# A change to a kernel

A Trainium2 kernel in raw Bass. Each change is traced through the code before it is run; then its result is given, and at the end why.

## The inputs

From the reference program:

~~~python
D_MODEL = 1024
BATCH = 1
SEQ = 256
DEPTH = 1
D_MIX = 1024
HG_HEADS = 4
HG_KDIM = 128
HG_VDIM = 128
HG_WIDTH = HG_HEADS * HG_VDIM
HG_CHUNK = 64
SW_HEADS = 4
SW_HDIM = 64
SW_WIDTH = SW_HEADS * SW_HDIM
SW_PATTERNS = ((128, 1), (512, 4), (2048, 16))
SW_BLOCK = 128
RK_HEADS = 4
RK_HDIM = 64
RK_WIDTH = RK_HEADS * RK_HDIM
RK_DECAY_LORA = 64
RK_AAA_LORA = 64
RK_MV_LORA = 32
RK_GATE_LORA = 128
RK_GN_EPS = 64e-5
HG_IN = 4 * HG_WIDTH
SW_IN = 3 * SW_WIDTH
RK_IN = 3 * RK_WIDTH + RK_DECAY_LORA + RK_AAA_LORA + RK_GATE_LORA
N_IN = HG_IN + SW_IN + RK_IN
D_FF = 2816
CONV_W = 3
PLE_DIM = 256
NORM_EPS = 1e-6
MEM_LEN = 256
EPS = 1e-6
NEG_INF = -1e30
CONV_WIDTH = 512
CONV_KERNEL = 31
NSA_HEADS = 8
HEAD_DIM = 64
NSA_WIDTH = NSA_HEADS * HEAD_DIM
NSA_KV_GROUPS = 2
HEADS_PER_GROUP = NSA_HEADS // NSA_KV_GROUPS
KV_WIDTH = NSA_KV_GROUPS * HEAD_DIM
MIX_WIDTH = CONV_WIDTH + NSA_WIDTH
ROT_DIM = HEAD_DIM // 4
ROPE_THETA = 500000.0
CMP_BLOCK = 32
CMP_STRIDE = 16
def setup_inputs(seed=0):
    out = dict(first_inputs(seed))
    for name, value in second_inputs(seed + 1).items():
        if name != "x":
            out[name + "_2"] = value
    return out
def setup_inputs(seed=0):
    import zlib
    import numpy as np
    out = dict(_drawn_inputs(seed))
    spreads = {}
    factors = {'norm_mix_g': 3.71,
     'norm_ffn_g': 4.109,
     'norm_ple_g': 8.0,
     'final_norm_g': 2.787,
     'hgrn_gnorm_g': 7.196,
     'rwkv_w2': 8.0,
     'rwkv_a0': 4.623,
     'rwkv_a2': 5.119,
     'rwkv_k_k': 6.656,
     'rwkv_k_a': 4.307,
     'rwkv_ln_w': 8.0,
     'rwkv_ln_b': 8.0,
     'ffn_conv_b': 4.439,
     'mix_norm_g_2': 5.917,
     'conv_dw_b_2': 3.35,
     'conv_ln_g_2': 6.249,
     'conv_ln_b_2': 7.512,
     'cmp_pos_2': 8.0,
     'cmp_b1_2': 8.0,
     'cmp_b2_2': 8.0,
     'mem_q_norm_g_2': 8.0,
     'mem_kv_norm_g_2': 8.0,
     'peer_norm_g_2': 8.0,
     'peer_w_q_2': 4.173,
     'peer_sub_keys_2': 4.145,
     'peer_u_2': 4.582,
     'peer_v_2': 4.157,
     'final_norm_g_2': 2.823}
    for name, (base, spread) in spreads.items():
        noise = np.random.default_rng([zlib.crc32(name.encode()), seed]).standard_normal(out[name].shape)
        drawn = base * np.exp(spread * noise) if base else spread * noise
        out[name] = jnp.asarray(drawn.astype(out[name].dtype))
    for name, factor in factors.items():
        out[name] = (out[name] * factor).astype(out[name].dtype)
    return out
~~~

## The kernel

This version passes the check below. Parts that the changes do not touch are left out, as marked.

~~~python
import concourse.bass as bass
import numpy as np
from concourse import mybir
from contextlib import ExitStack
F32 = mybir.dt.float32
F32R = mybir.dt.float32r
I32 = mybir.dt.int32
U32 = mybir.dt.uint32
ALU = mybir.AluOpType
ACT = mybir.ActivationFunctionType
AX = mybir.AxisListType
P = 128
T = 256
TT = T // P
D = 1024
KD = D // P
CW = 512
# ... lines 18 to 29 left out
CONV_K, CONV_T = 31, 4
# ... lines 31 to 42 left out
EARLY = EARLY_SELECT + EARLY_GATES
# ... lines 44 to 53 left out
LAST_QUARTER_LAST = ((0, 0), (0, 1), (1, 0), (1, 1), (0, 2), (1, 2), (0, 3), (1, 3))
# ... lines 55 to 60 left out
for _name, _count in (("w_in feature", 5), ("w_in token", 3), ("mem_k", 2), ("mem_v", 2), ("w_out", 2), ("ffn_up", 11), ("ple_proj, ffn_down", 6),
                      ("ple_gate", 2), ("w_in_2 token", 3), ("w_in_2 feature", 2), ("w_out_2", 2), ("mem_q", 2), ("mem_o", 2), ("peer_q", 4), ("peer early u", EARLY // 4),
                      ("peer early v", EARLY // 4), ("peer", (P - EARLY) // 2 + 1)):
# ... lines 64 to 67 left out
    plan, at = {}, 0
# ... lines 69 to 83 left out
    first = []
# ... lines 85 to 110 left out
class Lane:
    def __init__(self, sem, chained):
        self.sem, self.chained, self.n, self.steps, self.known = sem, chained, 0, [], {}
        self.strand, self.last = "main", {"main": 0}
    def now(self):
        return (self.sem, self.last[self.strand])
    def wait(self, *needs):
        for need in needs:
            if need is None or need[1] <= 0:
                continue
            sem, value = need
            if self.known.get(id(sem), 0) < value:
                self.known[id(sem)] = value
                self.steps.append(lambda e, sem=sem, value=value: e.wait_ge(sem, value))
    def do(self, f, *needs, own=None):
        self.wait(*needs)
# ... lines 127 to 129 left out
        self.last[self.strand] = self.n
        self.steps.append(lambda e: f(e).then_inc(self.sem, 1))
        return self.now()
    def quiet(self, f, *needs):
        self.wait(*needs)
        self.steps.append(f)
    def emit(self, e):
        for step in self.steps:
            step(e)
class Banks:
# ... lines 140 to 143 left out
    def take(self, n=1):
# ... lines 145 to 148 left out
        at = lo + turn % count
        self.turn[self.strand] = turn + n
        needs = [x for b in range(at, at + n) for x in self.free[b]]
        return at, self.pairs[at // 2][:, at % 2 * 512:(at % 2 + n) * 512], needs
    def release(self, at, n, *tokens):
        for b in range(at, at + n):
            self.free[b] = tokens
def build(nc, stream, cols, rows, consts0, consts1, consts2, x, mem, positions, small_w, cmp_w1, cmp_w2, peer_keys, p_t, out):
    ctx = ExitStack()
    with ctx:
        def sb(name, shape, dt=F32):
            return ctx.enter_context(nc.sbuf_tensor(name, shape, dt))
        def sem(name):
            return ctx.enter_context(nc.semaphore(name))
# ... lines 163 to 169 stand in the diff
        col = sb("col", [P, N_COLS])
        row = sb("row", [P, D])
        ident_iota = sb("ident_iota", [P, 2 * P])
        picks = sb("picks", [P, 3, T])
        ss = sb("ss", [P, 20])
        ident, iota = ident_iota[:, 0:P], ident_iota[:, P:2 * P]
        ps_chunk = [ctx.enter_context(nc.psum_tensor(f"ps_chunk{i}", [P, 1024], F32)) for i in range(2)]
        ps_misc = ctx.enter_context(nc.psum_tensor("ps_misc", [P, 4, 512], F32))
        misc = ps_misc[:, :, :].rearrange("p b n -> p (b n)")
        banks = Banks([ps_chunk[0][:, :], ps_chunk[1][:, :], misc[:, 0:1024], misc[:, 1024:2048]])
        s_w = [sem(f"s_w{i}") for i in range(UNITS)]
        s_hi1, s_hi = sem("s_hi1"), sem("s_hi")
        s_lo1, s_lo = sem("s_lo1"), sem("s_lo")
        s_use1, s_use = sem("s_use1"), sem("s_use")
        s_ev = sem("s_ev")
        s_out = sem("s_out")
        pe = Lane(sem("s_pe"), False)
        dve = Lane(sem("s_dve"), True)
        act = Lane(sem("s_act"), True)
        pool = Lane(sem("s_pool"), True)
        sp = Lane(sem("s_sp"), False)
# ... lines 191 to 222 left out
        def mm(out, lhsT, rhs, start=True, stop=True):
            return lambda e: e.matmul(out, lhsT, rhs, start=start, stop=stop, skip_group_check=True)
        def interleave(until=None, **strands):
# ... lines 226 to 235 left out
            while live and until not in through:
# ... lines 237 to 245 left out
        def weave(order, **strands):
# ... lines 247 to 258 left out
            for letter in order:
                if letter in left:
                    step(letter)
            while left:
# ... lines 263 to 274 left out
        def load(name, dst, src, *needs):
            if name not in sent:
                sent[name] = [sem("s_load_" + name), 0]
            group = sent[name]
            group[1] += 16
            act.quiet(lambda e: e.dma_start(dst, src).then_inc(group[0], 16), *needs)
# ... lines 281 to 296 left out
        sp.steps.append(feed)
        def over_chunks(lane, first, count, body):
            def run(e):
                n, end = first, first + count
                while n < end and (n == first or n % 2):
# ... lines 302 to 309 left out
                while n < end:
                    body(e, n % 2, n, n // 2)
                    n += 1
            lane.steps.append(run)
        widths = {STREAM["w_in token"][0] + 2: RK_H * RK_N, STREAM["w_in_2 token"][0] + 1: 280}
        def split_hi(e, q, n, width=CW):
            e.wait_ge(s_w[q], n * 16 + 16)
            for part, used_up, made in ((0, s_use1, s_hi1), (1, s_use, s_hi)):
                if not isinstance(n, int) or UNITS * n + q >= 2:
                    e.wait_ge(used_up, n * UNITS + (q - 1))
                s = slice(part * CW, part * CW + width)
                e.activation(w_hi[q % 2][:, s], raw[q][:, s], ACT.Copy).then_inc(made, 1)
        def split_lo(e, q, n, parts=(0, 1), width=CW):
            for part, high, made in [((0, s_hi1, s_lo1), (1, s_hi, s_lo))[i] for i in parts]:
                e.wait_ge(high, n * UNITS + (q + 1))
                s = slice(part * CW, part * CW + width)
                e.tensor_tensor(w_lo[q % 2][:, s], raw[q][:, s], w_hi[q % 2][:, s].bitcast(F32),
                                ALU.subtract).then_inc(made, 1)
        halves_of_unit = ((0, s_lo1, s_use1), (1, s_lo, s_use))
        split_ahead = [1]
        def split_chunks(first, count, act_hooks=(), dve_hooks=(), more=0, ahead=2):
            begin = split_ahead[0]
            split_ahead[0] = ahead
            for lane, split, hooks in ((act, split_hi, act_hooks), (dve, split_lo, dve_hooks)):
                def body(e, n, slot, hooked, begin=1, split=split, hooks=hooks):
# ... lines 335 to 337 left out
                    for q in range(begin, 2):
                        split(e, q, n)
                    hook(0)
                    for q in range(2, UNITS):
                        split(e, q, n)
                    hook(1)
                    split(e, 0, n + 1)
                def run(e, body=body, split=split, hooks=hooks):
# ... lines 346 to 371 left out
        def product3(e, o, stationary, moving, start, stop, low_x=None):
            for i, (a, b) in enumerate(((0, 0), (1, 0), (0, 1)) if low_x is None else ((0, 0), (0, 1), (1, 0))):
                if i == 2 and low_x is not None:
                    e.wait_ge(*low_x)
                last = e.matmul(o, stationary[a], moving[b], start=start and i == 0, stop=stop and i == 2,
                                skip_group_check=True)
            return last
        def high_x(e, o, w, k, start):
            for i, a in enumerate(w):
                e.matmul(o, a[:, k * P:(k + 1) * P], x_hi[:, k, :], start=start and i == 0, stop=False,
                         skip_group_check=True)
        def low_x(e, o, w, tiles, made):
            for k in tiles:
                e.wait_ge(*made[k][1])
                last = e.matmul(o, w[0][:, k * P:(k + 1) * P], x_lo[:, k, :], start=False, stop=k == KD - 1,
                                skip_group_check=True)
# ... lines 388 to 391 left out
        s_tile, tiles_made = sem("s_tile"), [0]
        def multiply(name, token_major, by_k=()):
# ... lines 394 to 396 left out
            def first_two(e, slot, n):
                units = [(ps_chunk[slot][:, q * T:(q + 1) * T], (w_hi[q], w_lo[q])) for q in range(2)]
                for k in range(KD):
                    e.wait_ge(*by_k[k][0])
                    for q, (o, w) in enumerate(units):
                        if k % 4 == 0:
                            e.wait_ge(halves_of_unit[k // 4][1], n * UNITS + (q + 1))
                        high_x(e, o, w, k, k == 0 and q == 0)
                for o, w in units:
                    for part, _, used_up in halves_of_unit:
                        low_x(e, o, w, range(4 * part, 4 * part + 4), by_k).then_inc(used_up, 1)
            def last_unit(e, slot, n):
                q = UNITS - 1
                w = (w_hi[q % 2], w_lo[q % 2])
                for t in range(TT):
                    for part, made, used_up in halves_of_unit:
                        k = 2 * q + part
                        if t == 0:
                            e.wait_ge(made, n * UNITS + (q + 1))
# ... lines 416 to 418 left out
                        if t == TT - 1:
                            last.then_inc(used_up, 1)
                    if t == 0:
                        last.then_inc(s_tile, 1)
            def body(e, slot, n, half):
                room(e, n)
                fresh = isinstance(n, int) and n == first and by_k
                for q in range(UNITS):
# ... lines 427 to 434 left out
                    for part, made, used_up in halves_of_unit:
                        e.wait_ge(made, n * UNITS + (q + 1))
# ... lines 437 to 450 left out
                        last.then_inc(used_up, 1)
            over_chunks(pe, first, count, body)
            return first, count
        s_eva = sem("s_eva")
# ... lines 455 to 464 left out
        def woven_products(u, n, q, part, some, token_major, ps, left, x_made=None, tile_end=False):
            width = widths.get(n, CW)
            w = (w_hi[u % 2], w_lo[u % 2])
            _, made, used_up = halves_of_unit[part]
            def run(e):
                e.wait_ge(made, u + 1)
# ... lines 471 to 487 left out
                if some:
                    last.then_inc(used_up, 1)
# ... lines 490 to 492 left out
        def woven_first_two(u, ps, left, by_k, i):
            units = [(ps[:, q * T:(q + 1) * T], (w_hi[q], w_lo[q])) for q in range(2)]
            def high(e):
                if i == 0 and u:
                    e.wait_ge(*left)
                for k in (2 * i, 2 * i + 1):
                    e.wait_ge(*by_k[k][0])
                    for q, (o, w) in enumerate(units):
                        if k % 4 == 0:
                            e.wait_ge(halves_of_unit[k // 4][1], u + q + 1)
                        high_x(e, o, w, k, k == 0 and q == 0)
            def low(e):
                o, w = units[i // 2 - 2]
                part = i % 2
                low_x(e, o, w, range(4 * part, 4 * part + 4), by_k).then_inc(halves_of_unit[part][2], 1)
            pe.quiet(high if i < 4 else low)
        def dense(first, count, token_major, evac, *needs, by_k=(), pairs=1, func=lambda n: ACT.Copy):
# ... lines 510 to 527 left out
            pe.wait(*needs)
# ... lines 529 to 531 left out
            if by_k and not token_major:
                woven_split(units[0])
                woven_split(units[1])
                for i in range(8):
                    woven_first_two(units[0], ps_chunk[first % pairs], left_by(first)[0], by_k, i)
# ... lines 537 to 557 left out
        def evacuated(n, *lanes):
            yield
            while out_of_dense[0] < n:
                yield "early"
            for lane in lanes:
                lane.wait((s_ev, n))
        def half_evacuated(n, *lanes):
            yield
            while half_out_of_dense[0] < n:
                yield "early"
            for lane in lanes:
                lane.wait((s_eva, dense_number[n - 1]))
        def copy_hook(first, dst):
            def hook(e, slot, m):
                e.wait_ge(s_use, m * UNITS + UNITS)
                at = m - first
                e.activation(dst(at) if isinstance(at, int) else dst(bass.ds(at, 1)), ps_chunk[slot][:, :],
                             ACT.Copy).then_inc(s_ev, 1)
# ... lines 576 to 580 left out
        s_part, s_sum = sem("s_part"), sem("s_sum_h")
        parts_made, sums_made = [0], [0]
        def square(t, cols, at, *needs):
            return act.do(lambda e: e.activation(xn[:, t, cols], h[:, t, cols], ACT.Square, accum_out=ss[:, at:at + 1]),
                          *needs, own=False)
        def prepare_root():
            act.quiet(lambda e: e.activation(ss[:, 15:16], c("one"), ACT.Sqrt))
        def inverse_root(squared, bias, *needs, scale=1.0 / D):
            made = []
            for t in range(TT):
                root = act.do(lambda e, t=t: e.activation(ss[:, ROOT + t:ROOT + t + 1], ss[:, 2 + t:3 + t], ACT.Sqrt,
                                                          scale=scale, bias=bias(t)), squared[t](), *needs, own=False)
                dve.do(lambda e, t=t: e.reciprocal(ss[:, INV + t:INV + t + 1], ss[:, ROOT + t:ROOT + t + 1]), root)
                made.append(dve.do(lambda e, t=t: e.tensor_scalar(diagonal[:, t, :], ident, ss[:, INV + t:INV + t + 1],
                                                                  None, ALU.mult)))
            return made
# ... lines 597 to 603 left out
        def scaled_x(src, gain, diagonals):
            taken = [banks.take() for _ in range(KD // 2)]
            place = lambda k: (2 * (k // 4) + k % 2, k // 2 % 2)
            turned = [None] * KD
# ... lines 608 to 615 left out
            for k in range(KD):
# ... lines 617 to 621 left out
        def turn(srcs, needs, evac, rows_out=P, banks_n=1):
            at, ps, free = banks.take(banks_n)
            for i, s in enumerate(srcs):
                done = pe.do(lambda e, i=i, s=s: e.transpose(ps[0:rows_out, i * P:(i + 1) * P], s, ident),
                             *needs, *free)
# ... lines 627 to 629 left out
        def into_x(src, k, gain, needs):
            pieces = [src[:, i * T:(i + 1) * T] for i in range(src.shape[1] // T)]
            high = [act.do(lambda e, i=i, piece=piece: e.activation(x_hi[:, k + i, :], piece, ACT.Copy, scale=gain(k + i)),
                           *needs, own=False) for i, piece in enumerate(pieces)]
            return [(high[i], dve.do(lambda e, i=i, piece=piece: e.scalar_tensor_tensor(
                out=x_lo[:, k + i, :], in0=piece, scalar=gain(k + i), in1=x_hi[:, k + i, :].bitcast(F32),
                op0=ALU.mult, op1=ALU.subtract), high[-1], own=False)) for i, piece in enumerate(pieces)]
        def feature_major(src, gain, needs, k0=0, tiles=KD):
            by_k = []
            for b in range(tiles // 2):
# ... lines 640 to 643 left out
                turn(pieces, needs, evac)
            return by_k
        def copy_evac(lane, dst):
            def evac(ps, done):
                if lane is act:
                    return (act.do(lambda e: e.activation(dst, ps, ACT.Copy), done),)
                return (dve.do(lambda e: e.tensor_copy(dst, ps), done),)
            return evac
        def softmax(products, heads, length, scale, add, mult, gate, weights, needs, stats):
            n = -(-heads * length // 512)
            at, ps, free = banks.take(n)
            done = products(ps, list(needs) + list(free))
# ... lines 656 to 690 left out
        def add_projection(name, by_k=()):
# ... lines 692 to 695 left out
            def add(e, slot, m):
                if m == first:
                    e.wait_ge(s_use, m * UNITS + UNITS)
                    e.tensor_tensor(h[:, :, 0:CW], h[:, :, 0:CW],
                                    ps_chunk[slot][:, :].rearrange("p (t n) -> p t n", t=TT), ALU.add).then_inc(s_ev, 1)
# ... lines 701 to 703 left out
                for t in range(TT):
                    e.wait_ge(*((s_tile, tile), (s_use, m * UNITS + UNITS))[t])
                    e.tensor_tensor(h[:, t, CW:D], h[:, t, CW:D], ps_chunk[slot][:, t * CW:(t + 1) * CW],
                                    ALU.add).then_inc(s_sum, 1)
                e.wait_ge(s_sum, sums + TT)
                e.sem_inc(s_ev, 1)
            def first_squares(e, slot, m):
                if m == first:
                    e.wait_ge(s_ev, first + 1)
                    for t in range(TT):
                        e.activation(xn[:, t, 0:CW], h[:, t, 0:CW], ACT.Square,
                                     accum_out=ss[:, PART + t:PART + t + 1]).then_inc(s_part, 1)
# ... lines 716 to 722 stand in the diff
            tile = tiles_made[0]
            parts, sums = parts_made[0], sums_made[0]
            parts_made[0], sums_made[0] = parts + TT, sums + TT
            def first_half(e):
                e.wait_ge(s_use, first * UNITS + end_0)
                e.tensor_tensor(h[:, :, 0:CW], h[:, :, 0:CW],
                                ps_chunk[first % 2][:, :].rearrange("p (t n) -> p t n", t=TT), ALU.add).then_inc(s_ev, 1)
            def first_squares(e):
                e.wait_ge(s_ev, first + 1)
                for t in range(TT):
                    e.activation(xn[:, t, 0:CW], h[:, t, 0:CW], ACT.Square,
                                 accum_out=ss[:, PART + t:PART + t + 1]).then_inc(s_part, 1)
            def second_half(e):
                e.wait_ge(s_part, parts + TT)
                e.tensor_scalar(ss[:, BIAS:BIAS + TT], ss[:, PART:PART + TT], 1.0 / D, EPS, ALU.mult, ALU.add)
                for t in range(TT):
                    e.wait_ge(*((s_tile, tile), (s_use, first * UNITS + 2 * UNITS))[t])
                    e.tensor_tensor(h[:, t, CW:D], h[:, t, CW:D], ps_chunk[(first + 1) % 2][:, t * CW:(t + 1) * CW],
                                    ALU.add).then_inc(s_sum, 1)
                e.wait_ge(s_sum, sums + TT)
                e.sem_inc(s_ev, 1)
            for i, (chunk, q) in enumerate(order):
                u, n = first * UNITS + i, first + chunk
                woven_split(u)
                last = i == len(order) - 1
                for part, some in ((0, 0), (1, 0), (0, 1), (1, 1)) if last else ((0, 0), (0, 1), (1, 0), (1, 1)):
                    if chunk == 0:
                        yield
                        while (q, some) not in x_parts:
# ... lines 752 to 759 stand in the diff
                    if (part, some) == (0, 0):
                        if i == end_0:
                            dve.wait(*needs)
                            dve.quiet(first_half)
                        woven_split(u + 1, not last)
                        if i == end_0:
                            act.quiet(first_squares)
                        if last:
                            prepare_root()
                    yield
            dve.quiet(second_half)
            dve.quiet(lambda e: split_lo(e, 0, first + 2, (1,)))
# ... lines 772 to 774 left out
        def part_of_x(src, first_q, count, t, x_parts):
            def evac(ps, done):
                hi, lo = (a[:, 2 * first_q:2 * (first_q + count), t * P:(t + 1) * P] for a in (x_hi, x_lo))
                ps = ps.rearrange("p (k n) -> p k n", n=P)
                a = act.do(lambda e: e.activation(hi, ps, ACT.Copy), done, own=False)
                return (dve.do(lambda e: e.tensor_tensor(lo, ps, hi.bitcast(F32), ALU.subtract), a, own=False),)
            made_x = turn([src[:, t, k * P:(k + 1) * P] for k in range(2 * count)], [dve.now()], evac)
            for q in range(first_q, first_q + count):
                x_parts[q, t] = made_x
        def split_second():
            if split_ahead[0] == 1:
                dve.wait((s_lo1, UNITS * chunk_at[0] + 1))
                for lane, split in ((act, split_hi), (dve, split_lo)):
                    lane.quiet(lambda e, split=split, n=chunk_at[0]: split(e, 1, n))
# ... lines 789 to 813 left out
        for lane, parts in ((act, None), (pool, (0,)), (dve, (1,))):
            for q in range(2):
                lane.quiet((lambda e, q=q: split_hi(e, q, 0)) if parts is None else
                           (lambda e, q=q, parts=parts: split_lo(e, q, 0, parts)))
# ... lines 818 to 827 left out
        def hgrn():
# ... lines 829 to 893 left out
            for t in range(TT):
# ... lines 895 to 900 left out
                a = act.do(lambda e, ps=ps, t=t: e.activation(O[:, t, :], ps, ACT.Copy), done)
# ... lines 902 to 976 left out
        def rwkv():
# ... lines 978 to 1104 left out
            masked_at = lambda level, *needs: pool.do(lambda e: e.tensor_tensor(
                ML, MT, masks[:, level if level < LEVELS else MASKS - 1, :].unsqueeze(1).broadcast_to([P, 8, P]), ALU.mult),
                *needs)
# ... lines 1108 to 1121 left out
            for level in range(1, LEVELS + 1):
                yield
                copied = []
                for h2, half in enumerate(halves):
# ... lines 1126 to 1129 left out
                    copied.append(act.do(lambda e, ps=ps, half=half: e.activation(flat(Y1[:, half, :]), ps, ACT.Copy),
# ... lines 1131 to 1155 left out
            for n in range(TT):
# ... lines 1157 to 1198 left out
                a = act.do(lambda e, ps=ps, n=n: e.activation(Y[:, n, :], ps[:, 0:T], ACT.Copy), ydone)
# ... lines 1200 to 1222 left out
        def memory_tokens():
# ... lines 1224 to 1233 left out
            a = act.do(lambda e: e.activation(h[:, 1, :], h[:, 1, :], ACT.Copy, scale=ss[:, 5:6]), a)
            yield
            yield from evacuated(8, pe, act, dve)
            for b in range(KD // 2):
# ... lines 1238 to 1240 left out
                if b == KD // 2 - 1:
# ... lines 1242 to 1244 left out
        s_kv = [sem(f"s_kv{slot}") for slot in range(2)]
        tokens_turned, first_chunks_read = [], []
        def dense_chunks():
# ... lines 1248 to 1251 left out
                    loaded[i] = later[i]()
                yield
            yield from dense(*STREAM["w_in token"], True, lambda n: Z[:, n, :])
            yield
            while not (tokens_turned and first_chunks_read):
                yield "early"
            k_first, v_first = STREAM["mem_k"][0], STREAM["mem_v"][0]
            for first, token_major in ((k_first, False), (v_first, True)):
                for n in (first, first + 1):
                    act.wait(*first_chunks_read, *[(s_kv[n % 2], 16)] * (n > k_first + 1))
# ... lines 1262 to 1268 stand in the diff
            yield from hgrn()
            yield from windows()
            x_again.append(load("x_again", h[:, :, :], x.rearrange("(t p) n -> p t n", p=P), pe.now(), dve.now(), act.now()))
            yield
            yield from evacuated(mem_multiplied, act, dve)
            for t in range(TT):
                part_of_x(mixed, 0, 2, t, x_parts)
                yield
            for t in range(TT):
                part_of_x(mixed[:, :, 512:768], 2, 1, t, x_parts)
                yield
        def rwkv_to_x():
# ... lines 1281 to 1283 left out
            for t in range(TT):
                part_of_x(mixed[:, :, 768:1024], 3, 1, t, x_parts)
# ... lines 1286 to 1294 left out
        added = added_by["w_out"]
        def ffn(added):
# ... lines 1297 to 1303 left out
            s_tap, s_sum, s_gv, s_gt = (sem(n) for n in ("s_tap", "s_sum", "s_gv", "s_gt"))
            def newest_tap(e, slot, m):
# ... lines 1306 to 1309 left out
                for piece in range(4):
                    at = i * 16 + (tap0 + 4 * piece)
                    last = e.activation(UC[:, slot, piece, :], ps_chunk[slot][:, piece * T:(piece + 1) * T],
# ... lines 1313 to 1315 left out
            def older_taps(e, slot, m):
                i = m - first
                for lag in (1, 2):
                    for piece in range(4):
# ... lines 1320 to 1325 left out
                        e.scalar_tensor_tensor(out=o, in0=ps_chunk[slot][:, piece * T:(piece + 1) * T - lag],
# ... lines 1327 to 1335 left out
            s_silu, s_gl = sem("s_silu"), sem("s_gl")
            def gated(e, slot, m):
# ... lines 1338 to 1355 left out
            pool.steps.append(low_parts)
# ... lines 1357 to 1360 left out
            for k in range(2):
                piece = PL[:, k * T:(k + 1) * T]
                a = act.do(lambda e, k=k, piece=piece: e.activation(hid_hi[:, k, :], piece, ACT.Copy))
# ... lines 1364 to 1366 left out
            split_chunks(first, count, act_hooks=(newest_tap, gate_silu), dve_hooks=(older_taps, gated), more=down_count)
            return ffn_down(GT_hi, GT_lo, s_gl, down_first, down_count, into_p)
        def ffn_down(GT_hi, GT_lo, s_gl, first, count, into_p):
            pe.wait(into_p, *[x for b in range(4, 8) for x in banks.free[b]])
            places["ple"] = cut(2 * D)
            def rows_of(e, u, x, k, out, begin, end):
                for half, made, used_up in halves_of_unit:
                    e.wait_ge(made, UNITS * first + u + 1)
                    for t in range(TT):
                        last = product3(e, out(t, half), [a[:, k, t * P:(t + 1) * P] for a in x],
                                        [w[u % 2][:, half * CW:(half + 1) * CW] for w in (w_hi, w_lo)], begin, end)
                    last.then_inc(used_up, 1)
# ... lines 1379 to 1381 left out
            def down(e):
                for k in range(NF):
                    if k % 2 == 0:
                        e.wait_ge(s_gl, k // 2 + 1)
                    rows_of(e, 2 + k, (GT_hi, GT_lo), k,
                            lambda t, half: ps_chunk[t][:, half * CW:(half + 1) * CW], k == 0, k == NF - 1)
            pe.steps.append(proj)
            pe.wait((s_ev, first))
            pe.steps.append(down)
            act.wait((s_use, UNITS * first + 2))
            proj_out = act.do(lambda e: e.activation(places["ple"], ps_misc[:, :, :].rearrange("p b n -> p (b n)"), ACT.Copy))
# ... lines 1393 to 1395 left out
            def half_sum(t, half):
                cols = slice(half * CW, (half + 1) * CW)
                return dve.do(lambda e: e.tensor_tensor(h[:, t, cols], h[:, t, cols], ps_chunk[t][:, cols], ALU.add),
# ... lines 1399 to 1411 left out
        def ple_and_norm(added):
# ... lines 1413 to 1419 left out
            def hook(e, slot, m):
                at = m - first
                if at == 0:
                    e.wait_ge(s_use, m * UNITS + UNITS)
                    e.activation(gate[:, :, halves[0]], ps_chunk[slot][:, :].rearrange("p (t n) -> p t n", t=TT),
                                 ACT.Sigmoid).then_inc(s_ev, 1)
                    return
                for t in range(TT):
                    e.wait_ge(*((s_tile, tile), (s_use, m * UNITS + UNITS))[t])
                    e.activation(gate[:, t, halves[1]], ps_chunk[slot][:, t * CW:(t + 1) * CW],
# ... lines 1430 to 1452 left out
            def first_squares(e, slot, m):
                if m == first:
                    cols = halves[0]
                    for src, made, at, over in ((h, s_ple_sum, PART, gate), (xn, s_gain, 10, ple)):
                        for t in range(TT):
                            e.wait_ge(made[t], 1)
                            e.activation(over[:, t, cols], src[:, t, cols], ACT.Square,
                                         accum_out=ss[:, at + t:at + t + 1]).then_inc(s_square, 1)
            s_ple, s_gate, s_square, s_bias = (sem(n) for n in ("s_ple", "s_gate", "s_square", "s_bias"))
            s_ple_sum, s_gain = ([sem(f"s_{n}{t}") for t in range(TT)] for n in ("ple_sum", "gain"))
# ... lines 1463 to 1485 left out
        def mixers_2():
# ... lines 1487 to 1502 left out
            x_parts, normed_ends = {}, []
# ... lines 1504 to 1523 left out
        def conv_module(Z2, first, x_parts):
# ... lines 1525 to 1532 left out
            made, summed = [], [None] * CONV_T
            sums_at = ps_chunk[0][:, :].rearrange("p (k t) -> p k t", t=T)
            def taps_by_pe():
                used_up = [None, None]
# ... lines 1537 to 1625 left out
        def nsa(Z2, first, causal, seen, seen_add, inv, pos_raw, cmpw1, cmpw2, begin, x_parts):
# ... lines 1627 to 1647 left out
            made = {}
# ... lines 1649 to 1659 left out
            def rope(x, count, four):
# ... lines 1661 to 1663 left out
                dve.wait(made["angles"])
# ... lines 1665 to 1668 left out
            def queries():
                made["consts"] = yield from begin()
                dve.wait(made["consts"][0])
# ... lines 1672 to 1778 left out
            def tile(t, needs):
                PC, PCT, PT, W, stats = buffers[t]
                turn_w, length = 0, (t + 1) * P
                for lane in (pe, dve, act):
                    lane.wait(*needs)
# ... lines 1784 to 1835 left out
        def memory(added, *ends):
# ... lines 1837 to 1847 left out
            x_parts = {}
# ... lines 1849 to 1996 left out
        early = nc.dram_tensor("early_rows", [EARLY, P, T], F32, kind="Internal").ap()
        s_spill = [sem(f"s_spill{b}") for b in range(2)]
        s_gel, s_own, s_hih, s_hid = (sem(n) for n in ("s_gel", "s_own", "s_hih", "s_hid"))
        gel = [row[:, s * T:(s + 1) * T] for s in range(4)]
        u_early = UNITS * STREAM["peer early u"][0]
        chunk_early = STREAM["peer early u"][0]
        def u_products(e, b, w, u, tiles, part):
            _, made, used_up = halves_of_unit[part]
            e.wait_ge(made, u + 1)
            for k in tiles:
                last = product3(e, ps_chunk[b][:, 0:T], [a[w][:, k * P:(k + 1) * P] for a in (w_hi, w_lo)],
                                [x[:, k, :] for x in (x_hi, x_lo)], k == 0, k == KD - 1)
            if k % 4 == 3:
                last.then_inc(used_up, 1)
        def bank_left(e, i):
            if not isinstance(i, int) or i > 1:
                e.wait_ge(s_gel, i - 1)
        def early_gelu(e, q, i):
# ... lines 2015 to 2017 left out
            e.activation(gel[q % 2], ps_chunk[q % 2][:, 0:T], ACT.Gelu_apprx_tanh).then_inc(s_gel, 1)
            e.wait_ge(s_gel, i + 1)
            dst = early[i, :, :] if isinstance(i, int) else early[bass.ds(i, 1), :, :].rearrange("a p n -> p (a n)")
            e.dma_start(dst, gel[q % 2]).then_inc(s_spill[q % 2], 16)
        def ahead(e, q, chunk, i):
            split_hi(e, (q + 1) % 4, chunk + (chunk_early + (q + 1) // 4))
        s_back = [sem(f"s_back{q}") for q in range(4)]
        def fetch(e, q, c=0):
            i = c * 4 + q
            src = early[i, :, :] if isinstance(i, int) else early[bass.ds(i, 1), :, :].rearrange("a p n -> p (a n)")
            e.dma_start(gel[(q + 2) % 4], src).then_inc(s_back[q % 4], 16)
        def early_rows():
            def tensor_rows(e, last):
                def four(c):
                    for q in range(UNITS):
                        bank_left(e, c * 4 + q)
                        for part in range(2):
                            u_products(e, q % 2, q % 2, c * 4 + (u_early + q), range(4 * part, 4 * part + 4), part)
# ... lines 2036 to 2049 left out
            def pool_rows(e):
                for q in range(1, UNITS):
                    split_lo(e, q, chunk_early)
                with e.Fori(1, EARLY // 4) as c:
                    for q in range(UNITS):
                        split_lo(e, q, c + chunk_early)
                for q in range(2):
                    split_lo(e, q, chunk_early + EARLY // 4)
            pe.steps.append(lambda e: tensor_rows(e, False))
            pool.wait((s_lo1, u_early + 1), (s_lo, u_early + 1))
            pool.steps.append(pool_rows)
            return activation_rows, tensor_rows
        def peer_gates():
# ... lines 2063 to 2066 left out
            s_eq, s_rows, s_cols, s_made, s_kept = (sem(n) for n in ("s_eq", "s_rows", "s_cols", "s_made", "s_kept"))
# ... lines 2068 to 2095 left out
            def kept_body(e, n, g):
                e.wait_ge(s_made, n + 1)
                o = G[:, n, :] if isinstance(n, int) else G[:, bass.ds(n, 1), :].rearrange("p a n -> p (a n)")
                e.activation(o, ps_misc[:, g, :], ACT.Copy).then_inc(s_kept, 1)
# ... lines 2100 to 2105 left out
            def tensor_gates(e):
                def row(c, q, part):
# ... lines 2108 to 2110 left out
                    u_products(e, q % 2, q % 2, c * 8 + (u_early + EARLY_SELECT + q), range(4 * part, 4 * part + 4), part)
# ... lines 2112 to 2127 left out
            dve.steps.append(lambda e: loop(e, hot_body))
            pe.steps.append(tensor_gates)
            act.steps.append(activation_gates)
            for lane in work:
                lane.wait((s_kept, groups))
        def peer_experts():
            v_chunk = STREAM["peer early v"][0]
# ... lines 2135 to 2137 left out
            u0 = UNITS * first
# ... lines 2139 to 2141 left out
            def v_unit(e, b, w, i, u, begin=False, end=False):
                e.wait_ge(s_hid, i + 1)
                for half, made, used_up in halves_of_unit:
                    e.wait_ge(made, u + 1)
                    for t in range(TT):
                        last = product3(e, ps_misc[:, 2 * t + half, :],
                                        [x[:, b, t * P:(t + 1) * P] for x in (hid_hi, hid_lo)],
                                        [a[w][:, half * CW:(half + 1) * CW] for a in (w_hi, w_lo)], begin, end)
                    last.then_inc(used_up, 1)
            def gate_row(e, b, slot, i, row_of_i=None):
                at = i if row_of_i is None else row_of_i
                g = G[:, :, at] if isinstance(at, int) else G[:, :, bass.ds(at, 1)].rearrange("p t a -> p (t a)")
                e.tensor_tensor(own[b], gel[slot], g, ALU.mult).then_inc(s_own, 1)
# ... lines 2155 to 2165 left out
            def activation_early(e):
                def four(c, end=False):
                    for q in range(UNITS):
                        begin = isinstance(c, int) and c == 0
                        if not (begin and q == 0):
                            split_hi(e, q, c + v_chunk)
# ... lines 2172 to 2180 left out
            def vector_early(e):
                def four(c):
                    for q in range(UNITS):
# ... lines 2184 to 2186 left out
                        if begin and q < 2:
                            e.wait_ge(s_gel, EARLY - 1 + q)
# ... lines 2189 to 2193 left out
                            e.wait_ge(s_lo1, v0 + 2)
                            e.wait_ge(s_lo, v0 + 2)
                        split_lo(e, q, c + v_chunk)
                four(0)
                with e.Fori(1, EARLY // 4) as c:
                    four(c)
            def unused(e, u):
                e.wait_ge(s_lo, u + 1)
                e.wait_ge(s_use, u)
                e.sem_inc(s_use1, 1)
                e.sem_inc(s_use, 1)
# ... lines 2205 to 2212 stand in the diff
                unused(e, u0 + 1)
                u_row(1, 1)
                v_row(0, 0)
                with e.Fori(1, rest // 2) as m:
                    for b in range(2):
                        u_row(b, m * 2 + b)
# ... lines 2219 to 2236 stand in the diff
                    pair(0)
                    with e.Fori(1, rest // 2) as m:
                        pair(m)
                    split(e, 1, first + rest // 2)
# ... lines 2241 to 2248 stand in the diff
            dve.wait(have_gain, *[(s_w[2 + t], 16 * (first + count)) for t in range(TT)])
            act.wait((s_own, P))
            squared = []
            for half, done in ((0, s_use1), (1, s_use)):
                dve.wait((done, u0 + 2 * rest + 2))
                added = [dve.do(lambda e, t=t, half=half: e.tensor_tensor(
                    h[:, t, halves[half]], h[:, t, halves[half]], ps_misc[:, 2 * t + half, :], ALU.add), own=False)
                    for t in range(TT)]
                squared.append([act.do(lambda e, t=t, half=half: e.activation(
                    row[:, halves[t]], h[:, t, halves[half]],
# ... lines 2259 to 2270 left out
            scaled = [dve.do(lambda e: e.tensor_scalar(hg[0], hg[0], ss[:, INV:INV + 1], None, ALU.mult)),
                      act.do(lambda e: e.activation(hg[1], hg[1], ACT.Copy, scale=ss[:, INV + 1:INV + 2]),
# ... lines 2273 to 2303 left out
def feature_units(w):
    return w.reshape(KD, P, -1, P).transpose(2, 1, 0, 3).reshape(-1, P, UNIT)
# ... lines 2306 to 2310 left out
def in_order(units, order):
    return units[[UNITS * chunk + q for chunk, q in order]]
def lay_out(a):
# ... lines 2314 to 2319 left out
    parts["w_out"] = in_order(token_units(a["w_out"][0]), LAST_QUARTER_LAST)
# ... lines 2321 to 2334 left out
    for name, (first, count) in STREAM.items():
# ... lines 2336 to 2338 left out
    u = a["peer_u_2"][0].reshape(P, P, KD, P).transpose(0, 3, 2, 1).reshape(P, P, UNIT)
    v = a["peer_v_2"][0].reshape(P, P, D)
    peer = stream[UNITS * STREAM["peer early u"][0]:]
# ... lines 2342 to 2347 left out
        at, n = COLS[name]
        cols[:, at:at + n] = value
    tiles = lambda v: v.reshape(-1, P).T
    for name, (at, n) in COLS.items():
# ... lines 2352 to 2363 left out
    for name, (at, n) in ROWS_1.items():
# ... lines 2365 to 2389 left out
~~~

## The check

Each version is built for the chip and then run in the instruction-level simulator with its race detector on. The run must end, and the outputs must be finite and agree with the reference within bounds. A version can fail by a data race, a semaphore race, a deadlock, NaN or inf, wrong values, a read of memory that it has not written, or a refusal by the build. The simulator fills memory that was never written with NaN and refuses most reads of bytes that still belong to an earlier tile.

## Change 1, to the kernel above

~~~diff
--- before.py
+++ after.py
@@ -163,7 +163,8 @@
         raw = [sb(f"raw{i}", [P, UNIT]) for i in range(UNITS)]
         w_hi = [sb(f"w_hi{i}", [P, UNIT], F32R) for i in range(2)]
         w_lo = [sb(f"w_lo{i}", [P, UNIT], F32R) for i in range(2)]
-        x_hi, x_lo = sb("x_hi", [P, KD, T], F32R), sb("x_lo", [P, KD, T], F32R)
+        x_both = sb("x_both", [P, 2, KD, T], F32R)
+        x_hi, x_lo = x_both[:, 0, :, :], x_both[:, 1, :, :]
         hid_hi, hid_lo = sb("hid_hi", [P, 2, T], F32R), sb("hid_lo", [P, 2, T], F32R)
         h = sb("h", [P, TT, D])
         xn = sb("xn", [P, TT, D])
@@ -716,7 +717,7 @@
                     e.activation(ss[:, 15:16], c("one"), ACT.Sqrt)
             split_chunks(first, count, act_hooks=(None, first_squares), dve_hooks=(add,), ahead=1)
             return [(s_sum, sums + t + 1) for t in range(TT)]
-        def woven_projection(name, order, x_parts, needs, banks_left=()):
+        def woven_projection(name, order, x_parts, needs):
             first, _ = STREAM[name]
             end_0 = order.index((0, UNITS - 1)) + 1
             tiles_made[0] += 1
@@ -752,8 +753,6 @@
                             yield "early"
                         pe.wait(*x_parts[q, some])
                     if q == 0 and part == 0 and some == 0:
-                        while chunk == 1 and not all(a in x_parts for a in banks_left):
-                            yield "early"
                         pe.wait(*banks.free[n % 2 * 2], *banks.free[n % 2 * 2 + 1])
                     woven_products(u, n, q, part, some, True, ps_chunk[n % 2], ((s_ev, n - 1),) * 2,
                                    tile_end=last and part == 1)
@@ -1262,7 +1261,7 @@
                     yield from dense(n, 1, token_major, lambda n: Z[:, n % 2, :], *tokens_turned)
                     act.quiet(lambda e, n=n: e.dma_start(kv[n - k_first], Z[:, n % 2, :]).then_inc(s_kv[n % 2], 16),
                               (s_ev, n + 1))
-            yield from woven_projection("w_out", LAST_QUARTER_LAST, x_parts, x_again, ((2, 0), (2, 1)))
+            yield from woven_projection("w_out", LAST_QUARTER_LAST, x_parts, x_again)
         x_parts, x_again = {}, []
         mem_multiplied = STREAM["w_out"][0]
         def hgrn_and_windows():
@@ -2205,8 +2204,15 @@
             def tensor_rest(e):
                 def u_row(b, j):
                     bank_left(e, j + EARLY)
-                    for part in range(2):
-                        u_products(e, b, 0, j * 2 + u0, range(4 * part, 4 * part + 4), part)
+                    halves_of_x = ps_chunk[b][:, 0:2 * T].rearrange("p (x t) -> p x t", t=T)
+                    for part, made, used_up in halves_of_unit:
+                        e.wait_ge(made, j * 2 + (u0 + 1))
+                        for k in range(4 * part, 4 * part + 4):
+                            e.matmul(halves_of_x, w_hi[0][:, k * P:(k + 1) * P], x_both[:, :, k, :], start=k == 0,
+                                     stop=False, skip_group_check=True)
+                            last = e.matmul(halves_of_x[:, 0, :], w_lo[0][:, k * P:(k + 1) * P], x_hi[:, k, :],
+                                            start=False, stop=k == KD - 1, skip_group_check=True)
+                        last.then_inc(used_up, 1)
                 def v_row(b, j, end=False):
                     v_unit(e, b, 1, j + EARLY, j * 2 + (u0 + 3), end=end)
                 u_row(0, 0)
@@ -2219,18 +2225,26 @@
                         v_row(1 - b, m * 2 + (b - 1))
                 unused(e, u0 + 2 * rest)
                 v_row(1, rest - 1, end=True)
-            def gelu(e, b, j):
+            s_low, s_both = sem("s_low"), sem("s_both")
+            def low_out(e, b, j):
                 e.wait_ge(s_use, j * 2 + (u0 + 1))
                 e.wait_ge(s_own, j + (EARLY - 1))
-                e.activation(gel[b], ps_chunk[b][:, 0:T], ACT.Gelu_apprx_tanh).then_inc(s_gel, 1)
+                e.activation(gel[b], ps_chunk[b][:, T:2 * T], ACT.Copy).then_inc(s_low, 1)
+            def halves_added(e, b, j):
+                e.wait_ge(s_low, j + 1)
+                e.tensor_tensor(gel[b], gel[b], ps_chunk[b][:, 0:T], ALU.add).then_inc(s_both, 1)
+            def gelu(e, b, j):
+                e.wait_ge(s_both, j + 1)
+                e.activation(gel[b], gel[b], ACT.Gelu_apprx_tanh).then_inc(s_gel, 1)
             def gated(e, b, j):
                 e.wait_ge(s_gel, j + (EARLY + 1))
                 gate_row(e, b, b, j + EARLY)
-            def row_pairs(split, work_on_row):
+            def row_pairs(split, work_on_row, between=lambda e, b, j: None):
                 def run(e):
                     def pair(m):
                         for b in range(2):
                             split(e, 2 * b + 1, m + first)
+                            between(e, b, m * 2 + b)
                             split(e, (2 * b + 2) % 4, m + (first + b))
                             work_on_row(e, b, m * 2 + b)
                     split(e, 0, first)
@@ -2241,8 +2255,8 @@
                 return run
             have_gain = load("gain_2", xn[:, 0, :], rows[3:4, :].broadcast_to([P, D]))
             pe.steps += [tensor_early, tensor_rest]
-            act.steps += [activation_early, row_pairs(split_hi, gelu)]
-            dve.steps += [vector_early, row_pairs(split_lo, gated)]
+            act.steps += [activation_early, row_pairs(split_hi, gelu, low_out)]
+            dve.steps += [vector_early, row_pairs(split_lo, gated, halves_added)]
             prepare_root()
             gain, hg = xn[:, 0, :], [raw[2 + t][:, :] for t in range(TT)]
             halves = [slice(0, CW), slice(CW, D)]
~~~

### Trace

1. The hunks in order.
 - `x_hi` and `x_lo` become slices of one `x_both` [P, 2, KD, T] F32R.
 - `woven_projection` loses `banks_left` and the trace-time loop that yields "early" until (2,0) and (2,1) are in `x_parts`. The call drops the argument. This touches `ps_chunk[n % 2]` and `banks.free`.
 - `u_row` in `tensor_rest` writes `ps_chunk[b][:, 0:2*T]` with two matmuls per k instead of three.
 - New `s_low` and `s_both`, `low_out` (ACT) and `halves_added` (DVE). `gelu` now reads `gel[b]`.
 - `row_pairs` gains `between`, placed between the two splits.

2. x_both. Two tensors of 8·256·4 = 8192 bytes per partition become one of 16384, so space does not grow. `x_both[:, 0, :, :]` drops a dimension and leaves [P, KD, T]. The printed uses, `x_hi[:, k, :]`, `x_hi[:, 2 * first_q:..., t * P:...]` and `.bitcast(F32)` on a slice, all work on such a view. Unprinted uses are left out. The names keep their writers (`into_x`, `part_of_x`), so both halves are written before the rows.

3. u_row operands. `halves_of_x` is columns 0..511 of `ps_chunk[b]`, viewed [128, 2, 256]: 512 fp32 = 2 KiB, exactly the first bank of that pair. The moving operand `x_both[:, :, k, :]` is [128, 2, 256], free steps 2048 and 1, 512 columns. The Trainium skill's limit is 512 moving columns and one bank per matmul, and both are met exactly. The partition stays in dim 0.

4. Is the accumulation right? At k=0 the first matmul has `start=True`, clears the bank's bits and writes w_hi·x_hi into columns 0..255 and w_hi·x_lo into 256..511. The next, `w_lo[0]` by `x_hi[:, 0, :]`, has `start=False` and falls on columns whose bits are set, so it adds (the Trainium skill's PSUM page: flags 0 accumulate where the bit is set). For k=1..7 both add. No second start falls in the bank during the row. The three products of `product3` are all present, the third in the upper half. The sum of the halves equals the old result up to rounding.

5. Counts in u_row. Old: `e.wait_ge(made, u + 1)` with u = j*2+u0; new: `j * 2 + (u0 + 1)`, equal. Old `used_up` rose at k=3 and k=7; new `last.then_inc(used_up, 1)` once per part, after k=3 and k=7. Row 0 takes `s_use` to u0+1, `unused(e, u0 + 1)` to u0+2, row 1 to u0+3, `v_row(0, 0)` to u0+4. The sequence is as it was.

6. Who reads the bank, and is the next writer held? `low_out(j)` waits `s_use` ≥ j*2+u0+1, met only by row j's last matmul. Matmuls complete in order, so all 512 columns are ready. `halves_added(j)` waits `s_low` ≥ j+1, so ACT and DVE never read the bank together. `u_row(b, j+2)` calls `bank_left`, which waits `s_gel` ≥ j+EARLY+1, reached by `gelu(j)`. That came after `s_both` = j+1, hence after both PSUM reads. Row j+1 uses the other pair, so the bank is never shared.

7. gel[b] reuse. `low_out(j)` writes `gel[b]` after `s_own` ≥ j+EARLY-1, which is `gate_row` of row j-2, the slot's last reader for j ≥ 2. At j=0 the wait is EARLY-1 and at j=1 EARLY, the same values the old `gelu` used for the same slot. `low_out` does stand one split earlier on ACT, but the wait is its own and does not rely on the split. The in-place add is ordered by `s_low`, the in-place gelu by `s_both`, and `gated` by `s_gel`. Same-engine neighbours on ACT (split_hi) touch other bytes. The add takes one PSUM and one SBUF input, legal on VectorE.

8. Could the new order deadlock? Row 0: ACT does split unit u0, split u0+1, `low_out(0)`, split u0+2, `gelu(0)`. DVE does split_lo u0, u0+1, `halves_added(0)`, split_lo u0+2, `gated(0)`. PE row 0 needs only unit u0. `unused(e, u0 + 1)` needs `s_lo` ≥ u0+2, given before `halves_added(0)`. Then row 1 needs unit u0+2, and its split needs slot 0 free from row 0, which `low_out(0)` has already awaited.
 Middle row j=10: split u0+21 needs unit u0+19, i.e. `v_row` of row 8, which needs row 8's hidden value, from `gated(8)`, earlier on DVE. `low_out(10)` needs `u_row(10)`, issued after that v row, with its unit u0+20 split at j=9 and its bank left by `gelu(8)`. `gelu(10)` needs `halves_added(10)`, which stands behind only `gated(9)` and split_lo u0+21. Nothing points forward.
 Last row j=rest-1: `low_out` and `halves_added` run within the last pair; the final split of unit u0+2·rest+1 follows. `unused(e, u0 + 2 * rest)` sees its split from the same pair. No cycle.

9. Loop expressions. `between(e, b, m * 2 + b)` hands j in the form `work_on_row` gets. s_low and s_both start at 0 and reach `rest`. Each has one incrementing engine and one waiting engine, so no wait can be met by another increment. Two more semaphores against the 256 on the core, of which some are reserved; the total cannot be formed from the printed lines.

10. The removed guard. On entry to chunk 1 at q=0 it held the trace until (2,0) and (2,1) existed, so that `pe.wait(*banks.free[...])` saw releases from their `turn` calls. If those turns were traced later and took banks of `ps_chunk[n % 2]`, a transpose would fall into an open accumulation, with its evacuation unordered against chunk 1's matmuls. Does the trace come to that? `LAST_QUARTER_LAST` puts (1,0) third. Units (0,0) and (0,1) each have four products with `if chunk == 0: yield` plus a final `yield`: 16 yields. The other strand needs one step for each `part_of_x`: after (0,0) it has (0,1), then (2,0), then (2,1), three further steps. Moreover (0,1) must already exist, which leaves only two. With any comparable stepping both turns precede chunk 1. The stepping order of `weave`, `Banks`' ranges and the strands are left out, so this rests on 16 yields against three steps rather than on a closing line.

11. Weighing. The row change closes: bank by `bank_left`, `gel` by the `s_own` wait, order by `s_low` and `s_both`. The riskiest new access is `halves_added` reading PSUM, closed by `e.wait_ge(s_both, j + 1)` before `s_gel` rises. The remaining risk is the dropped guard, which would show as a race on a PSUM bank between PE and an evacuating engine, and the yield count makes it unlikely. The forecast is a pass.

Verdict before the run: it passes the check (chance of passing: 75 in 100).

### Result

The version passed the check. It also gave the right result on a Trainium2 chip.

## Why change 1 passed

A near version was refused by the build:

~~~text
AssertionError: tensor_tensor: in0 and in1 cannot both be in PSUM; an instruction reads at most one non-scalar input from PSUM (copy one to SBUF first)
  line 138, in emit: step(e)
  line 2248, in run: pair(0)
  line 2244, in pair: between(e, b, m * 2 + b)
  line 2232, in halves_added: e.tensor_tensor(gel[b], ps_chunk[b][:, 0:T], ps_chunk[b][:, T:2 * T], ALU.add).then_inc(s_both, 1)
~~~

From that version to this one:

~~~diff
--- before.py
+++ after.py
@@ -2226,9 +2226,12 @@
                 unused(e, u0 + 2 * rest)
                 v_row(1, rest - 1, end=True)
-            s_both = sem("s_both")
-            def halves_added(e, b, j):
+            s_low, s_both = sem("s_low"), sem("s_both")
+            def low_out(e, b, j):
                 e.wait_ge(s_use, j * 2 + (u0 + 1))
                 e.wait_ge(s_own, j + (EARLY - 1))
-                e.tensor_tensor(gel[b], ps_chunk[b][:, 0:T], ps_chunk[b][:, T:2 * T], ALU.add).then_inc(s_both, 1)
+                e.activation(gel[b], ps_chunk[b][:, T:2 * T], ACT.Copy).then_inc(s_low, 1)
+            def halves_added(e, b, j):
+                e.wait_ge(s_low, j + 1)
+                e.tensor_tensor(gel[b], gel[b], ps_chunk[b][:, 0:T], ALU.add).then_inc(s_both, 1)
             def gelu(e, b, j):
                 e.wait_ge(s_both, j + 1)
@@ -2253,5 +2256,5 @@
             have_gain = load("gain_2", xn[:, 0, :], rows[3:4, :].broadcast_to([P, D]))
             pe.steps += [tensor_early, tensor_rest]
-            act.steps += [activation_early, row_pairs(split_hi, gelu)]
+            act.steps += [activation_early, row_pairs(split_hi, gelu, low_out)]
             dve.steps += [vector_early, row_pairs(split_lo, gated, halves_added)]
             prepare_root()
~~~

The row's result now lies in two halves of one PSUM bank, columns `0:T` and `T:2 * T`, and something must add them. That is where the change could most easily have broken. The line that keeps it legal is `e.tensor_tensor(gel[b], gel[b], ps_chunk[b][:, 0:T], ALU.add)`: one SBUF input and one PSUM input. ACT's `low_out` has already copied the upper half into `gel[b]`.

The near version gave both halves straight to the add, `ps_chunk[b][:, 0:T], ps_chunk[b][:, T:2 * T]`, and the build stopped: "in0 and in1 cannot both be in PSUM". The message names that very line. The rule is in the message and on the Trainium skill's PSUM page, which adds that trn2 reads the second such input as zeros without an error. The refused version gave no program.

The detour through ACT brings an ordering duty. `e.wait_ge(s_low, j + 1)` keeps ACT's and VectorE's reads of the bank apart and orders the copy before the add. `e.wait_ge(s_both, j + 1)` in `gelu` delays `s_gel`, for which `bank_left` makes TensorE wait before it writes the bank again. The single `start=k == 0` per row clears the bits once, so the w_lo·x_hi product adds to the x_hi half. The version also gave the right result on a chip.

The trace in hindsight. The forecast was right. Step 7 decided it: "The add takes one PSUM and one SBUF input, legal on VectorE", the rule on which the near version fell; steps 4 and 6 closed the accumulation and the reuse of the bank. 

Recounted: `bank_left` for row j+2 waits for j+EARLY+1, which `gelu(j)` supplies; unit u0+19 is the `v_row` of row 8; two units of eight yields make 16.

Step 10 rested on the left-out bodies of `weave` and `Banks`. The pass settles that the removed guard did no harm in this build; it does not show how near the margin was. Step 8 took the making of the hidden value from lines that are left out.

To carry over. When a change leaves partial sums in two PSUM regions to be added, check that the adding VectorE instruction takes at most one tensor input from PSUM, and that the copy which frees the other input is ordered before the add and before the bank is written again.
